# A change to a kernel

A Trainium2 kernel in Tile for eight cores. Each change is traced through the code before it is run; then its result is given, and at the end why.

## The inputs

From the reference program:

~~~python
D_MODEL = 1024
BATCH = 1
SEQ = 1024
DEPTH = 1
DEC_BATCH = 1
DEC_SEQ = 256
PAST_LEN = 128
F32 = jnp.float32
HEAD_DIM = 64
MIX_WIDTH = D_MODEL
N_HEADS_A = MIX_WIDTH // (2 * HEAD_DIM)
WIDTH_A = N_HEADS_A * HEAD_DIM
N_HEADS_B = MIX_WIDTH // (2 * HEAD_DIM)
N_KV_B = N_HEADS_B // 4
WIDTH_B = N_HEADS_B * HEAD_DIM
KV_WIDTH_B = N_KV_B * HEAD_DIM
IN_COLS = 3 * WIDTH_A + WIDTH_B + 2 * KV_WIDTH_B
SPLITS = (WIDTH_A, 2 * WIDTH_A, 3 * WIDTH_A, 3 * WIDTH_A + WIDTH_B, 3 * WIDTH_A + WIDTH_B + KV_WIDTH_B)
DILATED_PATTERNS = ((128, 1), (512, 4), (2048, 16))
ROPE_THETA = 500000.0
ROPE_DIMS_A = HEAD_DIM // 4
AXIAL_THETA = 10000.0
GRID_W = 64
Q_BLOCK = 128
N_GROUPS = 4
EXPERTS_PER_GROUP = 8
N_EXPERTS = N_GROUPS * EXPERTS_PER_GROUP
TOP_K_IN_GROUP = 2
D_EXPERT = D_MODEL // 2
MOE_BLOCK = 128
EPS = 1e-6
NEG = -1e30
kernel_name = 'hybrid_dilated_axial_hmoe_encoder'
_drawn_inputs = setup_float32
def setup_float32(seed: int = 0) -> dict:
    key = jax.random.key(0)
    ks = jax.random.split(key, 26)
    D = D_MODEL
    nrm = jax.random.normal
    return {
        'x_prompt': nrm(ks[0], (BATCH, SEQ, D), F32),
        'x_sample': nrm(ks[1], (DEC_BATCH, DEC_SEQ, D), F32),
        'c_prompt': nrm(ks[2], (BATCH, D), F32),
        'c_sample': nrm(ks[3], (DEC_BATCH, D), F32),
        'ln1_g': 1.0 + 0.05 * nrm(ks[4], (DEPTH, D), F32),
        'ln2_g': 1.0 + 0.05 * nrm(ks[5], (DEPTH, D), F32),
        'w_ada': 0.5 * D ** -0.5 * nrm(ks[6], (DEPTH, D, 6 * D), F32),
        'b_ada': 0.02 * nrm(ks[7], (DEPTH, 6 * D), F32),
        'w_in': D ** -0.5 * nrm(ks[8], (DEPTH, D, IN_COLS), F32),
        'w_out': MIX_WIDTH ** -0.5 * nrm(ks[9], (DEPTH, MIX_WIDTH, D), F32),
        'qn_g': 1.0 + 0.05 * nrm(ks[10], (DEPTH, HEAD_DIM), F32),
        'kn_g': 1.0 + 0.05 * nrm(ks[11], (DEPTH, HEAD_DIM), F32),
        'on_a_g': 1.0 + 0.05 * nrm(ks[12], (DEPTH, WIDTH_A), F32),
        'on_b_g': 1.0 + 0.05 * nrm(ks[13], (DEPTH, WIDTH_B), F32),
        'w_rg': D ** -0.5 * nrm(ks[14], (DEPTH, D, N_GROUPS), F32),
        'b_rg': 0.01 * nrm(ks[15], (DEPTH, N_GROUPS), F32),
        'w_re': D ** -0.5 * nrm(ks[16], (DEPTH, D, N_EXPERTS), F32),
        'b_re': 0.01 * nrm(ks[17], (DEPTH, N_EXPERTS), F32),
        'w1': D ** -0.5 * nrm(ks[18], (DEPTH, N_EXPERTS, D, D_EXPERT), F32),
        'w3': D ** -0.5 * nrm(ks[19], (DEPTH, N_EXPERTS, D, D_EXPERT), F32),
        'w2': D_EXPERT ** -0.5 * nrm(ks[20], (DEPTH, N_EXPERTS, D_EXPERT, D), F32),
        'lnf_g': 1.0 + 0.05 * nrm(ks[21], (D,), F32),
        'w_adaf': 0.5 * D ** -0.5 * nrm(ks[22], (D, 2 * D), F32),
        'b_adaf': 0.02 * nrm(ks[23], (2 * D,), F32),
    }
def setup_float32(seed=0):
    import zlib
    import numpy as np
    out = dict(_drawn_inputs(seed))
    spreads = {}
    factors = {'ln1_g': 4.974,
     'ln2_g': 3.299,
     'qn_g': 8.0,
     'kn_g': 8.0,
     'on_a_g': 4.43,
     'on_b_g': 4.625,
     'b_rg': 37.895,
     'b_re': 8.0}
    for name, (base, spread) in spreads.items():
        noise = np.random.default_rng([zlib.crc32(name.encode()), seed]).standard_normal(out[name].shape)
        drawn = base * np.exp(spread * noise) if base else spread * noise
        out[name] = jnp.asarray(drawn.astype(out[name].dtype))
    for name, factor in factors.items():
        out[name] = (out[name] * factor).astype(out[name].dtype)
    return out
def setup_inputs():
    return {k: jnp.asarray(v).astype(jnp.bfloat16) for k, v in setup_float32(0).items()}
~~~

## The kernel

This version passes the check below. Parts that the changes do not touch are left out, as marked.

~~~python
import numpy as np
import concourse.bass as bass
from concourse import mybir
from concourse.kernels.custom_comms.mesh import (
    tile_mesh_allgather_device as mesh_ag,
    tile_mesh_alltoall_device as mesh_a2a,
)
from concourse.replica_groups import get_dma_mask_from_physical, logical_to_physical_core_id
from concourse.libnrt import PhysicalAddress
F32 = mybir.dt.float32
BF16 = mybir.dt.bfloat16
F16 = mybir.dt.float16
# ... lines 13 to 17 left out
ds = bass.ds
# ... lines 19 to 24 left out
def _tables():
# ... lines 26 to 34 left out
    cc, sc = tab(tok % 64, 32, f(10000.0))
    cb = np.concatenate([cr, cr, cc, cc], -1)
    sb = np.concatenate([-sr, sr, -sc, sc], -1)
    rope = np.concatenate([a.reshape(128, -1) for a in (ca, sa, cb, sb)], 1)
    d = p[:, None] - (np.arange(1920)[None] - 896)
    m = (abs(d) <= 64) * 1 + ((d % 4 == 0) & (abs(d) <= 256)) + ((d % 16 == 0) & (abs(d) <= 1024))
    mask = np.where(m > 0, np.log(np.maximum(m, 1)), -1e30).astype(f)
# ... lines 42 to 50 left out
    for i, q in enumerate((3, 4, 5, 1)):
# ... lines 52 to 55 left out
    misc = np.concatenate([ident, pad, tri, iota, tokid, sel, tsel.reshape(128, 320), fold, p[:, None] // 32 == np.arange(4), p[:, None] % 32 == np.arange(32)], 1).astype(f)
    return misc, rope, mask
def kernel(tc, ins, outs):
    nc = tc.nc
    misc_np, rope_np, mask_np = _tables()
    misc_d = nc.inline_tensor(misc_np, name="misc_tab")
    rope_d = nc.inline_tensor(rope_np, name="rope_tab")
    mask_d = nc.inline_tensor(mask_np, name="mask_tab")
    V, S, G, T = nc.vector, nc.scalar, nc.gpsimd, nc.tensor
    def rsqrt(out, in0, scale, eps):
        V.tensor_scalar(out=out, in0=in0, scalar1=scale, scalar2=eps, op0=ALU.mult, op1=ALU.add)
        S.activation(out=out, in_=out, func=ACT.Sqrt)
        V.reciprocal(out=out, in_=out)
    def newton(y, v, t, eng):
        V.tensor_scalar(out=y.bitcast(I32), in0=v.bitcast(I32), scalar1=1, scalar2=None, op0=ALU.logical_shift_right)
        V.tensor_scalar(out=y.bitcast(I32), in0=y.bitcast(I32), scalar1=-1.0, scalar2=1597463007.0, op0=ALU.mult, op1=ALU.add)
        for _ in range(3):
            if eng is V:
                V.scalar_tensor_tensor(out=t, in0=y, scalar=-0.5, in1=y, op0=ALU.mult, op1=ALU.mult)
                V.tensor_tensor(out=t, in0=t, in1=v, op=ALU.mult)
                V.scalar_tensor_tensor(out=y, in0=t, scalar=1.5, in1=y, op0=ALU.add, op1=ALU.mult)
            else:
                eng.tensor_tensor(out=t, in0=y, in1=y, op=ALU.mult)
                eng.tensor_tensor(out=t, in0=t, in1=v, op=ALU.mult)
                eng.tensor_scalar(out=t, in0=t, scalar1=-0.5, scalar2=1.5, op0=ALU.mult, op1=ALU.add)
                eng.tensor_tensor(out=y, in0=y, in1=t, op=ALU.mult)
    h2all = nc.dram_tensor("h2all", [1280, 1024], F16)
    pbuf = nc.dram_tensor("pbuf", [1408, 1024], BF16)
    from contextlib import ExitStack
    with ExitStack() as top:
        pp = top.enter_context(tc.tile_pool(name="pp", bufs=1))
        ps = top.enter_context(tc.psum_pool(name="ps", bufs=2))
        def ps_s():
            return ps.tile([128, 1024], F32, tag="s", name="ps_s")
        def ps_s3(shape, dt=F32):
            return ps.tile(shape, dt, tag="s", name="ps_s3")
        def ps_t(shape, dt):
            return ps.tile(shape, dt, tag="t", name="ps_t")
        def ps_o(shape, dt=F32):
            return ps.tile(shape, dt, tag="o", name="ps_o")
        qk_cm = tc.tile_pool(name="qk", bufs=1)
# ... lines 97 to 104 stand in the diff
        xT = p1.tile([128, 8, 1280], BF16, name="xT")
        xsrc = [ins["x_prompt"][0][i * 128 : (i + 1) * 128, :] for i in range(8)]
        xsrc += [ins["x_sample"][0][i * 128 : (i + 1) * 128, :] for i in range(2)]
# ... lines 108 to 116 stand in the diff
        def load_mod(q):
            src = w_ada if q < 6 else w_adaf
            base = (q if q < 6 else q - 6) * 1024
            nc.sync.dma_start(out=wa[:, :, q, :], in_=src[:, :, ds(pid * 128 + base, 128)])
# ... lines 121 to 143 stand in the diff
        iotaF = tabs[:, 128:256]
# ... lines 145 to 193 stand in the diff
        V.tensor_scalar_add(cf[:], cf[:], 1.0)
        V.reciprocal(out=cf[:], in_=cf[:])
        V.tensor_mul(cf[:], cf[:], ctv)
        cs4 = pp.tile([128, 8, 4], F16, name="cs4")
        cfv = cf[:].rearrange("p (s k) -> p k s", s=2)
        V.tensor_copy(out=cs4[:, :, 0:2], in_=cfv)
        V.tensor_sub(cs4[:, :, 2:4], cfv, cs4[:, :, 0:2])
        pv = ps_t([128, 24], BF16)
        T.transpose(pv[:], vrow[:], identB[0:24, 0:24])
        vec = pp.tile([128, 24], F32, name="vec")
        V.tensor_copy(out=vec[:], in_=pv[:])
        modc = pp.tile([128, 8, 8, 2], F32, name="modc")
        def do_mod(q0, q1):
            n = q1 - q0
            pm = ps_o([128, n, 4])
            for q in range(n):
                for kc in range(8):
                    T.matmul(pm[:, q, :], lhsT=wa[:, kc, q0 + q, :], rhs=cs4[:, kc, :], start=(kc == 0), stop=(kc == 7))
            ml = pp.tile([128, n, 2], F32, name=f"ml{q0}")
            V.tensor_tensor(out=ml[:], in0=pm[:, :, 0:2], in1=vec[:, q0:q1].unsqueeze(2).to_broadcast([128, n, 2]), op=ALU.add)
            V.tensor_tensor(out=ml[:], in0=pm[:, :, 2:4], in1=ml[:], op=ALU.add)
            pr = ps_o([2 * n, 128])
            T.transpose(pr[:], ml[:].rearrange("p q s -> p (q s)"), identF)
            row = pp.tile([2 * n, 128], F32, name=f"mrow{q0}")
            V.tensor_copy(out=row[:], in_=pr[:])
            allm = p1.tile([2 * n, 8, 128], F32, name=f"mall{q0}")
            mesh_ag(tc, allm[:], row[:], "R a c -> S a R c", replica_groups=RG)
            return allm
        def use_mod(q0, q1, allm):
            n = q1 - q0
            pt = ps_t([128, 8, 2 * n], F32)
            for r in range(8):
                T.transpose(pt[:, r, :], allm[:, r, :], identF[0 : 2 * n, 0 : 2 * n])
            V.tensor_copy(out=modc[:, :, q0:q1, :], in_=pt[:].rearrange("p r (q s) -> p r q s", s=2))
        SH1, SC1, G1, SH2, SC2, G2, SHF, SCF = range(8)
        def gain(q, vo, name):
            t = pp.tile([128, 8, 2], F32, name=name)
            V.scalar_tensor_tensor(
# ... lines 232 to 238 stand in the diff
            for k in range(8):
                T.transpose(pt[:, k, :], xts[i][:, k * 128 : (k + 1) * 128], identB[:])
            V.tensor_copy(out=xT[:, :, i * 128 : (i + 1) * 128], in_=pt[:])
        def x_square(i):
# ... lines 243 to 254 stand in the diff
        cosB = rope[:, 160:800].rearrange("p (t d) -> p t d", d=64)
        sinB = rope[:, 800:1440].rearrange("p (t d) -> p t d", d=64)
# ... lines 257 to 272 stand in the diff
        cosA = rope[:, 0:80].rearrange("p (t d) -> p t d", d=8)
        sinA = rope[:, 80:160].rearrange("p (t d) -> p t d", d=8)
        def qkv_mm(t):
            pq = ps_s()
            for j in range(2):
# ... lines 278 to 285 stand in the diff
            for j in range(2):
                tt = t + j
                V.scalar_tensor_tensor(out=proj[:, tt, :], in0=pq[:, j * 512 : j * 512 + 384], scalar=rx[:, tt : tt + 1], in1=biasb[:, s, :], op0=ALU.mult, op1=ALU.add)
        def rope_calc(t0):
            t1 = t0 + 2
            n = t1 - t0
            xa = proj[:, t0:t1, 0:128].rearrange("p t (g d) -> p t g d", g=2)
            x1, x2 = xa[:, :, :, 0:8], xa[:, :, :, 8:16]
            ca = cosA[:, t0:t1].unsqueeze(2).to_broadcast([128, n, 2, 8])
            sa = sinA[:, t0:t1].unsqueeze(2).to_broadcast([128, n, 2, 8])
            tm = [p1.tile([128, n, 2, 8], F32, tag=f"ra{i}", name="ra") for i in range(4)]
            G.tensor_tensor(out=tm[0][:], in0=x1, in1=ca, op=ALU.mult)
            G.tensor_tensor(out=tm[1][:], in0=x2, in1=sa, op=ALU.mult)
            G.tensor_tensor(out=tm[2][:], in0=x1, in1=sa, op=ALU.mult)
            G.tensor_tensor(out=tm[3][:], in0=x2, in1=ca, op=ALU.mult)
            G.tensor_tensor(out=x1, in0=tm[0][:], in1=tm[1][:], op=ALU.subtract)
            G.tensor_tensor(out=x2, in0=tm[2][:], in1=tm[3][:], op=ALU.add)
            xb = proj[:, t0:t1, 128:256]
            sq = p1.tile([128, n, 128], F32, tag="sq", name="sq")
            S.activation(out=sq[:], in_=xb, func=ACT.Square)
            st = p1.tile([128, n, 2], F32, tag="st", name="st")
            V.tensor_reduce(out=st[:], in_=sq[:].rearrange("p t (g d) -> p t g d", g=2), axis=AX.X, op=ALU.add)
            rsqrt(st[:], st[:], 1.0, 64 * EPS)
            t2 = p1.tile([128, n, 128], F32, tag="t2", name="t2")
            xs = xb.rearrange("p t (h w i) -> p t h w i", h=4, w=2)
            t2v = t2[:].rearrange("p t (h w i) -> p t h w i", h=4, w=2)
            sg = sinG[:, t0:t1].rearrange("p t g (h w i) -> p t (g h) w i", h=2, w=2)
            for w in range(2):
                G.tensor_tensor(out=t2v[:, :, :, w, :], in0=xs[:, :, :, 1 - w, :], in1=sg[:, :, :, w, :], op=ALU.mult)
            V.tensor_tensor(out=sq[:], in0=xb, in1=cosG[:, t0:t1].rearrange("p t g d -> p t (g d)"), op=ALU.mult)
            V.tensor_add(sq[:], sq[:], t2[:])
            V.tensor_tensor(
                out=xb.rearrange("p t (g d) -> p t g d", g=2),
                in0=sq[:].rearrange("p t (g d) -> p t g d", g=2),
                in1=st[:].unsqueeze(3).to_broadcast([128, n, 2, 64]),
                op=ALU.mult,
            )
            pr = proj[:, t0:t1, 0:256].rearrange("p t (h g d) -> p t h g d", h=2, g=2)
            stg = qk.tile([128, n, 2, 3, 2, 64], F16, tag="stg", bufs=2, name="stg")
            for h in range(2):
                q, kk = pr[:, :, h, 0, :], pr[:, :, h, 1, :]
                S.copy(out=stg[:, :, h, 0, 0, :], in_=q)
                S.copy(out=stg[:, :, h, 2, 0, :], in_=kk)
                G.tensor_copy(out=stg[:, :, h, 0, 1, :], in_=stg[:, :, h, 0, 0, :])
                V.tensor_sub(stg[:, :, h, 1, 0, :], q, stg[:, :, h, 0, 0, :])
                V.tensor_sub(stg[:, :, h, 2, 1, :], kk, stg[:, :, h, 2, 0, :])
                G.tensor_copy(out=stg[:, :, h, 1, 1, :], in_=stg[:, :, h, 1, 0, :])
            vv = proj[:, t0:t1, 256:384]
            S.copy(out=vh[:, t0:t1, :], in_=vv)
            rope_calc.last = st
            return stg
        def rope_T(t0, stg):
            t1 = t0 + 2
            for h in range(2):
                pt = ps_t([128, 3, 2, 128], F16)
                for a in range(3):
                    for t in range(2):
                        T.transpose(pt[:, a, t, :], stg[:, t, h, a].rearrange("p c d -> p (c d)"), identH[:])
# ... lines 344 to 380 stand in the diff
        pq = qkv_mm(2)
        qkv_out(2, pq)
        st0 = rope_calc(0)
        for i in range(4, 8):
            x_square(i)
        x_rms(4, 8)
        x_tile(6)
        x_tile(7)
        pq = qkv_mm(4)
        qkv_out(4, pq)
# ... lines 391 to 393 left out
        x_tile(8)
        x_tile(9)
        xown = pp.tile([128, 8, 160], BF16, name="xown")
        nc.sync.dma_start(out=xown[:, :, 0:128], in_=xT[:, :, ds(pid * 128, 128)])
        nc.sync.dma_start(out=xown[:, :, 128:160], in_=xT[:, :, ds(pid * 32 + 1024, 32)])
        fold(1)
        x_square(8)
        x_square(9)
        x_rms(8, 10)
        pq = qkv_mm(6)
        qkv_out(6, pq)
        rope_T(2, st2)
        st4 = rope_calc(4)
        pq = qkv_mm(8)
        qkv_out(8, pq)
        rope_T(4, st4)
        mallH = qk.tile([12, 1024], F16, name="mallH")
        S.copy(out=mallH[:], in_=mall[:].rearrange("a r c -> a (r c)"))
# ... lines 412 to 415 left out
        warm = pp.tile([1, 1], F32, name="warm")
        S.activation(out=warm[:], in_=rope_calc.last[0:1, 0, 0:1], func=ACT.Exp, scale=0.0)
        p1_cm.__exit__(None, None, None)
        def wload(pool, name, inner, e0=0, e1=4, late=None):
            kk = 4096 // inner
            t = pool.tile([128, e1 - e0, kk, inner], BF16, name=f"sb_{name}_{e0}")
            for e in range(e0, e1):
                if late is not None:
                    edge = t[0:64, e - e0].rearrange("p (c k) n -> p c k n", c=4)[:, :, 0, 0:2]
                    tc.keep_in_program_order(G.tensor_copy(out=edge, in_=late[0:64, 0:4, 0:2]))
                src = ins[name][0][e].rearrange("(k p) n -> p k n", p=128)
# ... lines 427 to 437 left out
        nc.sync.dma_start(out=grid[:], in_=misc_d[:, 1115:1151])
        Wst = []
        for h in range(2):
            t = wo.tile([128, 4, 1024], BF16, name=f"Wout{h}")
            src = ins["w_out"][0][h * 512 : (h + 1) * 512, :].rearrange("(r q d) n -> r d q n", q=4, d=16)
# ... lines 443 to 451 left out
        sh2 = pp.tile([128, 2, 8, 2], F16, name="sh2")
        def fold_router():
            awf = at.tile([128, 2, 8, 36], F32, tag="sm", bufs=2, name="awf")
            for s in range(2):
                G.tensor_tensor(out=awf[:, s], in0=Wr[:], in1=a2[:, :, s : s + 1].to_broadcast([128, 8, 36]), op=ALU.mult)
            G.tensor_copy(out=aWr[:, 0], in_=awf[:])
            G.tensor_tensor(out=aWr[:, 1], in0=awf[:], in1=aWr[:, 0], op=ALU.subtract)
            G.tensor_copy(out=sh2[:, 0], in_=modc[:, :, SH2, :])
            G.tensor_tensor(out=sh2[:, 1], in0=modc[:, :, SH2, :], in1=sh2[:, 0], op=ALU.subtract)
        def make_router():
            pc2 = ps_o([2, 36])
            T.matmul(pc2[:], lhsT=onesB[0:1, 0:2], rhs=brow[:], start=True, stop=False)
            for hl in range(2):
                for m in range(8):
                    T.matmul(pc2[:], lhsT=sh2[:, hl, m, :], rhs=Wr[:, m, :], start=False, stop=(hl == 1 and m == 7))
            crow = pp.tile([2, 2, 36], F16, name="crow")
            V.tensor_copy(out=crow[:, 0], in_=pc2[:])
            V.tensor_tensor(out=crow[:, 1], in0=pc2[:], in1=crow[:, 0], op=ALU.subtract)
            pcb = ps_o([128, 2, 36])
            for s in range(2):
                for hl in range(2):
                    T.matmul(pcb[:, s, :], lhsT=selH[:, s * 128 : (s + 1) * 128], rhs=crow[:, hl], start=(hl == 0), stop=(hl == 1))
# ... lines 474 to 478 left out
        G.tensor_copy(out=mallR, in_=mallH[:])
        def make_row(q, eng):
            pt = ps_s()
            for c in range(2):
                T.matmul(pt[0:80, c * 512 : (c + 1) * 512], lhsT=tselH[:, q, :], rhs=mallR[:, c * 512 : (c + 1) * 512], start=True, stop=True)
            if q == 2:
                V.scalar_tensor_tensor(out=rowb[:, q, :], in0=pt[0:80, :], scalar=1.0, in1=lnfb[:], op0=ALU.add, op1=ALU.mult)
            else:
                eng(out=rowb[:, q, :], in_=pt[0:80, :])
# ... lines 488 to 490 left out
        nc.sync.dma_start(out=lnfb[:], in_=ins["lnf_g"].rearrange("(o n) -> o n", o=1).to_broadcast([80, 1024]))
        epsT = late.tile([128, 1], F32, name="epsT")
        G.memset(epsT[:], EPS)
        onesF = at.tile([128, 128], F32, name="onesF")
        G.memset(onesF[:], 1.0)
        class Q:
            def __init__(self, n, h, t0, i, nk):
                self.n, self.h, self.t0, self.i, self.nk, self.L = n, h, t0, i, nk, nk * 128
            def scores(self):
                h, t0, L = self.h, self.t0, self.L
                self.sc = ps_s()
                qt = slice((t0 + self.i) * 128, (t0 + self.i + 1) * 128)
                for c in range(0, L, 512):
                    w = min(512, L - c)
                    kk = slice(t0 * 128 + c, t0 * 128 + c + w)
                    T.matmul(self.sc[:, c : c + w], lhsT=qs[h][:, 0, qt], rhs=qs[h][:, 2, kk], start=True, stop=False)
                    T.matmul(self.sc[:, c : c + w], lhsT=qs[h][:, 1, qt], rhs=qs[h][:, 2, kk], start=False, stop=True)
            def rowmax(self):
# ... lines 509 to 519 left out
                else:
                    self.src = self.sc
                    V.tensor_reduce(out=self.nm[:], in_=self.sc[:, :L], axis=AX.X, op=ALU.max, negate=True)
# ... lines 523 to 528 left out
            def flip(self):
                self.pt = ps_t([128, 8, 128], F16)
                for k in range(self.nk):
                    T.transpose(self.pt[:, k, :], self.p[:, k * 128 : (k + 1) * 128], identH[:])
            def evac(self):
# ... lines 534 to 536 left out
                S.copy(out=b[:], in_=self.pt[:, 5:8])
                self.pT = [a[:, k, :] for k in range(5)] + [b[:, k, :] for k in range(3)]
            def pv(self):
                hs = slice(self.h * 64, self.h * 64 + 64)
                self.po = ps_o([128, 64])
# ... lines 542 to 550 left out
            def send(self):
                pt = ps_o([64, 128])
                T.transpose(pt[:], self.ob[:], identF)
                S.activation(out=osend[self.h][:, self.t0 + self.i, 0:128], in_=pt[:], func=ACT.Copy, scale=gsc[0:64, self.h : self.h + 1])
        class Pair:
            def __init__(self, n, h):
                self.n, self.h = n, h
            def scores(self):
                h = self.h
                self.sc = ps_s()
                kk = slice(1024, 1280)
                for i in range(2):
                    qt = slice(1024 + i * 128, 1152 + i * 128)
                    for a in range(2):
                        T.matmul(self.sc[:, i * 256 : i * 256 + 256], lhsT=qs[h][:, a, qt], rhs=qs[h][:, 2, kk], start=(a == 0), stop=(a == 1))
            def rowmax(self):
                self.nm = at.tile([128, 2], F32, tag="nm2", bufs=2, name="nm2")
                if self.h == 0:
                    mx = at.tile([128, 2], F32, tag="mx2", bufs=1, name="mx2")
                    sm = at.tile([128, 1024], F32, tag="sm", bufs=2, name="sm")
                    for i in range(2):
                        mo, c = 896 - i * 128, slice(i * 256, i * 256 + 256)
                        V.tensor_tensor_reduce(
                            out=sm[:, c], in0=self.sc[:, c], in1=mask[:, mo : mo + 256], scale=1.0, scalar=-3.0e38, op0=ALU.add, op1=ALU.max, accum_out=mx[:, i : i + 1]
# ... lines 575 to 577 left out
                else:
                    self.src = self.sc
                    V.tensor_reduce(out=self.nm[:], in_=self.sc[:, 0:512].rearrange("p (i k) -> p i k", i=2), axis=AX.X, op=ALU.max, negate=True)
            def exp(self):
                self.den = at.tile([128, 2], F32, tag="den2", bufs=2, name="den2")
                self.p = at.tile([128, 1024], F16, tag="p", bufs=3, name="p")
                for i in range(2):
                    c = slice(i * 256, i * 256 + 256)
# ... lines 586 to 588 left out
            def flip(self):
                self.pt = ps_t([128, 8, 128], F16)
                for k in range(4):
                    T.transpose(self.pt[:, k, :], self.p[:, k * 128 : (k + 1) * 128], identH[:])
# ... lines 593 to 595 left out
            def pv(self):
                hs = slice(self.h * 64, self.h * 64 + 64)
                self.po = ps_o([128, 2, 64])
# ... lines 599 to 601 left out
            def norm(self):
                self.ob = at.tile([128, 2, 64], F32, tag="osb2", bufs=2, name="osb2")
                V.tensor_tensor(out=self.ob[:], in0=self.po[:], in1=self.den[:].unsqueeze(2).to_broadcast([128, 2, 64]), op=ALU.mult)
# ... lines 605 to 608 left out
            def send(self):
                pt = ps_o([64, 2, 128])
                for i in range(2):
                    T.transpose(pt[:, i, :], self.ob[:, i, :], identF)
                S.activation(
                    out=osend[self.h][:, :, 128:160], in_=pt[:].rearrange("p i (r t) -> p (i r) t", t=32), func=ACT.Copy, scale=gsc[0:64, self.h : self.h + 1]
                )
        x2T = late.tile([128, 8, 160], F32, name="x2T")
        class P:
            def __init__(self, h):
                self.h = h
            def spread(self):
                self.tail = at.tile([128, 2, 4], F32, tag="tail", bufs=2, name="tail")
                m4 = grid[:, 0:4].unsqueeze(1).to_broadcast([128, 2, 4])
                V.tensor_tensor(out=self.tail[:], in0=m4, in1=sst[self.h][:, 8:10].unsqueeze(2).to_broadcast([128, 2, 4]), op=ALU.mult)
            def gather(self):
                pst = ps_o([8, 160])
# ... lines 626 to 638 left out
                    cc.wait_inc(cc.sems[1], i1, acquire=[self.orec[:]])
            def rms(self):
                pss = ps_o([128, 160])
                T.matmul(pss[:], lhsT=onesF[0:8, :], rhs=self.ssr[:], start=True, stop=True)
                v, ro, t = (at.tile([128, 160], F32, tag=n, name=n) for n in ("rv", "ro", "rt"))
                if self.h:
                    S.activation(out=v[:], in_=pss[:], func=ACT.Sqrt, scale=1.0 / 512, bias=epsT[:])
# ... lines 646 to 652 stand in the diff
                        sh = [128, m1 - m0, c1 - c0]
                        eng.tensor_tensor(
                            out=self.gr[:, m0:m1, c0:c1],
                            in0=modc[:, m0:m1, G1, s : s + 1].to_broadcast(sh),
                            in1=ro[:, c0:c1].unsqueeze(1).to_broadcast(sh),
                            op=ALU.mult,
                        )
            def mm(self, m0, m1, which=None, psum=None):
                which = range(m0, m1) if which is None else which
                if m0 in which:
                    self.pj = (psum or (ps_o if self.h else ps_s3))([128, m1 - m0, 160])
                    self.ms = slice(m0, m1)
# ... lines 665 to 667 left out
            def add(self):
                ms, gr = self.ms, self.gr
                V.tensor_tensor(out=gr[:, ms], in0=self.pj[:], in1=gr[:, ms], op=ALU.mult)
                V.tensor_tensor(out=x2T[:, ms], in0=gr[:, ms], in1=(x2T if self.h else xown)[:, ms], op=ALU.add)
        tiles = [(0, 0, i, 8) for i in range(2)] + [(0,), (1,)] + [(0, 0, i, 8) for i in range(2, 8)] + [(1, 0, i, 8) for i in range(8)]
        tiles = [(Q if len(a) > 1 else Pair)(n, *a) for n, a in enumerate(tiles)]
        N = len(tiles)
        P0, P1 = P(0), P(1)
        ET = mybir.EngineType
        with tc.manual_schedule(engines={ET.PE, ET.Activation, ET.DVE}):
            for j in range(N + 4):
# ... lines 679 to 687 left out
                if j == 9:
                    P0.spread()
                    P1.spread()
                if at_(3):
                    at_(3).pv()
                if at_(0):
                    at_(0).rowmax()
                if at_(1):
                    at_(1).inv()
                if at_(3):
                    at_(3).norm()
# ... lines 699 to 708 stand in the diff
                    cbias = make_router()
                if j == N:
                    P0.mm(0, 3, (0,))
                if j == N + 2:
                    P0.mm(0, 3, (1, 2))
                if j == 13:
                    P0.gather()
                    P0.exchange()
            P1.gather()
            P1.exchange()
            S.activation(out=warm[:], in_=identF[0:1, 0:1], func=ACT.Sqrt)
# ... lines 720 to 726 stand in the diff
            xsq = at.tile([128, 8, 160], BF16, tag="sm", bufs=2, name="xsq")
            x2h = at.tile([128, 8, 160], F16, tag="sm", bufs=2, name="x2h")
            x2la = at.tile([128, 2, 8, 160], F16, name="x2la")
            x2l, x2a = x2la[:, 0], x2la[:, 1]
            part = ps_t([128, 3, 76], F32)
            xqt = xsq[:].rearrange("p m (q t) -> p m t q", t=2)
            def after(m0, m1):
                ms = slice(m0, m1)
                last = m1 == 8
                S.copy(out=x2h[:, ms], in_=x2T[:, ms])
                S.activation(out=xsq[:, ms], in_=x2T[:, ms], func=ACT.Square)
                (V if last else G).tensor_tensor(out=x2l[:, ms], in0=x2T[:, ms], in1=x2h[:, ms], op=ALU.subtract)
            def modulate(m0, m1, eng):
                ms = slice(m0, m1)
                for s, (c0, c1) in enumerate(((0, 128), (128, 160))):
                    eng.tensor_tensor(out=x2a[:, ms, c0:c1], in0=x2T[:, ms, c0:c1], in1=a2[:, ms, s : s + 1].to_broadcast([128, m1 - m0, c1 - c0]), op=ALU.mult)
            def router_mm(g):
                m0, m1 = groups[g]
                def squares():
                    for j in range(2):
                        for m in range(m0, m1):
                            f = dict(start=m == m0, stop=m == m1 - 1)
                            T.matmul(part[:, g, j : j + 1], lhsT=xsq[:, m, j * 32 : j * 32 + 128], rhs=onesB[:, 0:1], **f)
                        for m in range(m0, m1):
                            f = dict(start=m == m0, stop=m == m1 - 1)
                            T.matmul(part[0:80, g, 74 + j : 75 + j], lhsT=xqt[:, m, j, :], rhs=onesB[:, 0:1], **f)
                def logits():
                    n = m1 - m0
                    for j in range(2):
                        i = 0
                        for m, k in [(m, k) for k in (0, 1) for m in range(m0, m1)] + [(m, 2) for m in range(m0, m1)]:
                            a, hl = ((x2h, 0), (x2h, 1), (x2l, 0))[k]
                            T.matmul(part[:, g, 2 + j * 36 : 38 + j * 36], lhsT=a[:, m, j * 32 : j * 32 + 128], rhs=aWr[:, hl, j, m, :], start=(i == 0), stop=(i == 3 * n - 1))
                            i += 1
                if m1 == 8:
                    logits()
                    squares()
                else:
                    squares()
                    logits()
# ... lines 767 to 772 stand in the diff
            modulate(3, 8, V)
            for i in range(3):
                router_mm(i)
            sums, r2 = late.tile([128, 76], F32, name="sums"), late.tile([128, 4], F32, name="r2")
            pl = sums[:, 2:74].rearrange("p (j e) -> p j e", j=2)
            G.memset(r2[:], 1.0)
            V.tensor_reduce(out=sums[:, 0:74], in_=part[:, :, 0:74].rearrange("p g c -> p c g"), axis=AX.X, op=ALU.add)
            V.tensor_reduce(out=sums[0:80, 74:76], in_=part[0:80, :, 74:76].rearrange("p g c -> p c g"), axis=AX.X, op=ALU.add)
# ... lines 781 to 785 left out
            for t in range(2):
                pt = ps.tile([80, 8, 128], F16, tag="s", name="ps_h")
                for m in range(8):
                    T.transpose(pt[:, m, :], hv[:, m, t, :], identH[:])
# ... lines 790 to 800 left out
        nc.sync.dma_start(out=foldF[:], in_=misc_d[:, 971:1115])
        foldB = kp.tile([128, 144], BF16, name="foldB")
        G.tensor_copy(out=foldB[:], in_=foldF[:])
        x2k = kp.tile([80, 2, 1024], F16, name="x2k")
        x2v = x2T[:].rearrange("p m (q t) -> p m t q", t=2)
        def keep_x2(t):
# ... lines 807 to 809 left out
            S.copy(out=x2k[:, t, :], in_=pt[0:80, :])
# ... lines 811 to 819 left out
        wide = lambda a, n: a[:].to_broadcast([128, 2, n])
        router = tc.manual_schedule(engines={ET.PE, ET.Activation, ET.DVE})
        router.__enter__()
        S.activation(out=hrow[:, 0, :], in_=pth[0], func=ACT.Copy, scale=r2[0:80, 2:3])
        S.activation(out=warm[:], in_=identF[0:1, 0:1], func=ACT.Exp)
        for j in range(2):
            V.scalar_tensor_tensor(out=lg[:, j, :], in0=pl[:, j, :], scalar=r2[:, j : j + 1], in1=cbias[:, j, :], op0=ALU.mult, op1=ALU.add)
        V.tensor_reduce(out=gmax[:], in_=gl, axis=AX.X, op=ALU.max)
        V.tensor_tensor(out=gd[:], in0=gl, in1=wide(gmax, 4), op=ALU.subtract)
        S.activation(out=ge[:], in_=gd[:], func=ACT.Exp)
        V.tensor_scalar(out=pen[:], in0=gd[:], scalar1=0.0, scalar2=-1e30, op0=ALU.is_lt, op1=ALU.mult)
        V.tensor_tensor(out=em[:].rearrange("p j (g e) -> p j g e", g=4), in0=el, in1=pen[:].unsqueeze(3).to_broadcast([128, 2, 4, 8]), op=ALU.add)
        V.tensor_tensor(out=hrow[:, 0, :], in0=hrow[:, 0, :], in1=rowb[:, 3, :], op=ALU.add)
        V.tensor_reduce(out=m1[:], in_=em[:], axis=AX.X, op=ALU.max)
        V.tensor_tensor(out=o1[:], in0=em[:], in1=wide(m1, 32), op=ALU.is_equal)
        V.scalar_tensor_tensor(out=em2[:], in0=o1[:], scalar=-2e30, in1=em[:], op0=ALU.mult, op1=ALU.add)
        V.tensor_reduce(out=m2[:], in_=em2[:], axis=AX.X, op=ALU.max)
        V.tensor_sub(dd[:], m2[:], m1[:])
        S.activation(out=e2[:], in_=dd[:], func=ACT.Exp)
        V.tensor_tensor(out=o2[:], in0=em2[:], in1=wide(m2, 32), op=ALU.is_equal)
        V.tensor_reduce(out=gs[:], in_=ge[:], axis=AX.X, op=ALU.add)
        S.activation(out=hrow[:, 1, :], in_=pth[1], func=ACT.Copy, scale=r2[0:80, 3:4])
        V.scalar_tensor_tensor(out=w1g[:], in0=e2[:], scalar=1.0, in1=gs[:], op0=ALU.add, op1=ALU.mult)
        V.reciprocal(out=w1g[:], in_=w1g[:])
        V.tensor_mul(w2g[:], w1g[:], e2[:])
        V.tensor_tensor(out=o1[:], in0=o1[:], in1=wide(w1g, 32), op=ALU.mult)
        V.tensor_tensor(out=o2[:], in0=o2[:], in1=wide(w2g, 32), op=ALU.mult)
        V.tensor_add(o1[:], o1[:], o2[:])
        pg = ps_o([32, 256])
        for j in range(2):
            T.transpose(pg[:, j * 128 : (j + 1) * 128], o1[:, j, :], identF)
        V.tensor_copy(out=gts[:, 0:128], in_=pg[:, 0:128])
        V.tensor_copy(out=gts[:, 128:160], in_=pg[:, 224:256])
        V.tensor_tensor(out=hrow[:, 1, :], in0=hrow[:, 1, :], in1=rowb[:, 3, :], op=ALU.add)
# ... lines 854 to 865 left out
        mkc = pp.tile([128, 10, 4], F16, name="mkc")
        pos = pp.tile([128, 10, 4], F16, name="pos")
        neg = mid.tile([128, 10, 4], F16, name="neg")
        cnt4 = pp.tile([1, 4], F32, name="cnt4")
        cntf = pp.tile([1, 1], F32, name="cntf")
        cnt = pp.tile([1, 1], U32, name="cnt")
# ... lines 872 to 874 left out
        pgt = ps_o([128, 10, 4])
# ... lines 876 to 878 left out
        V.tensor_scalar(out=mkc[:], in0=pgt[:], scalar1=0.0, scalar2=None, op0=ALU.is_gt)
        V.tensor_scalar(out=neg[:], in0=mkc[:], scalar1=-4096.0, scalar2=4096.0, op0=ALU.mult, op1=ALU.add)
        V.tensor_copy(out=tg[:, :, :, 1], in_=pgt[:])
        V.tensor_copy(out=tg[:, :, :, 2], in_=mkc[:])
        pp_ = ps_o([128, 10, 4])
        T.matmul(flat(pp_[:]), lhsT=triH[:], rhs=flat(mkc[:]), start=True, stop=False)
        for j in range(9):
            T.matmul(pp_[:, j + 1 : 10, :], lhsT=onesH[:], rhs=mkc[:, j, :].unsqueeze(1).to_broadcast([128, 9 - j, 4]), start=False, stop=(j == 8))
        V.tensor_tensor(out=pos[:], in0=pp_[:], in1=neg[:], op=ALU.add)
        make_row(0, S.copy)
        place.__exit__(None, None, None)
        mid_cm.__exit__(None, None, None)
        def count():
            pc = ps_t([1, 40], F32)
            T.matmul(pc[:], lhsT=onesH[:, 0:1], rhs=flat(mkc[:]), start=True, stop=True)
            V.tensor_reduce(out=cnt4[:], in_=pc[:].rearrange("p (j e) -> p e j", e=4), axis=AX.X, op=ALU.add)
# ... lines 895 to 1029 left out
        with tc.collective(replica_groups=RG, shared_outs=[y[:] for y in yall], sems=2) as cc:
# ... lines 1031 to 1040 left out
            for t in range(2):
                for arm in tc.SwitchCoreId([ET.Pool], n=128):
# ... lines 1043 to 1047 left out
                    cc.remote_dma(yall[t][:, rank, :], yo[t][:], remote_sem=cc.sems[t], pid=to.pnc, routing_id=to.rid, dma_engine_mask=route(rank))
# ... lines 1049 to 1052 left out
~~~

## The check

Each version is built for the chip and then run in the instruction-level simulator with its race detector on. The run must end, and the outputs must be finite and agree with the reference within bounds. A version can fail by a data race, a semaphore race, a deadlock, NaN or inf, wrong values, a read of memory that it has not written, or a refusal by the build. The simulator fills memory that was never written with NaN and refuses most reads of bytes that still belong to an earlier tile. Tile gives a tile its slot at its first write; tiles of one tag take their slots in the order in which the code first writes them, while other ready work may be reordered; a deadlock over slots is found when the kernel is built.

## Change 1, to the kernel above

~~~diff
--- before.py
+++ after.py
@@ -97,8 +97,8 @@
         qk = qk_cm.__enter__()
         p1_cm = tc.tile_pool(name="p1", bufs=1)
         p1 = p1_cm.__enter__()
+        pid = nc.sync.partition_id()
         misc = pp.tile([128, 129], F32, name="misc")
-        nc.scalar.dma_start(out=misc[:], in_=misc_d[:, 0:129])
         ct = pp.tile([128, 2, 8], BF16, name="ct")
         nc.sync.dma_start(out=ct[:, 0, :], in_=ins["c_prompt"][0].rearrange("(p k) -> p k", k=8))
         nc.sync.dma_start(out=ct[:, 1, :], in_=ins["c_sample"][0].rearrange("(p k) -> p k", k=8))
@@ -108,9 +108,6 @@
         xts = [p1.tile([128, 1024], BF16, name=f"xt{i}") for i in range(10)]
         def load_x(i):
             nc.sync.dma_start(out=xts[i][:], in_=xsrc[i])
-        for i in range(3):
-            load_x(i)
-        pid = nc.sync.partition_id()
         wa = p1.tile([128, 8, 8, 128], BF16, name="wa")
         w_ada = ins["w_ada"][0].rearrange("(p k) n -> p k n", k=8)
         w_adaf = ins["w_adaf"].rearrange("(p k) n -> p k n", k=8)
@@ -121,23 +118,56 @@
         vrow = pp.tile([24, 128], BF16, name="vrow")
         V.memset(vrow[:], 0.0)
         r128 = lambda a: a.rearrange("(r j) -> r j", j=128)
+        nc.sync.dma_start(out=misc[:], in_=misc_d[:, 0:129])
+        load_mod(0)
+        load_mod(1)
         nc.sync.dma_start(out=vrow[0:6, :], in_=ins["b_ada"][0].rearrange("(q n) -> q n", n=1024)[:, ds(pid * 128, 128)])
         nc.sync.dma_start(out=vrow[6:8, :], in_=ins["b_adaf"].rearrange("(q n) -> q n", n=1024)[:, ds(pid * 128, 128)])
-        load_mod(0)
-        load_mod(1)
-        nc.scalar.dma_start(out=vrow[8:16, :], in_=r128(ins["ln1_g"][0]))
-        nc.scalar.dma_start(out=vrow[16:24, :], in_=r128(ins["ln2_g"][0]))
+        nc.sync.dma_start(out=vrow[8:16, :], in_=r128(ins["ln1_g"][0]))
+        nc.sync.dma_start(out=vrow[16:24, :], in_=r128(ins["ln2_g"][0]))
+        load_x(0)
+        load_x(1)
         W = p1.tile([128, 8, 384], BF16, name="W")
         win = ins["w_in"][0].rearrange("(k p) n -> p k n", p=128)
         kv = pid // 4
-        def load_W():
+        def load_W(k0, k1):
             for i, off in enumerate((pid * 64, pid * 64 + 512, pid * 64 + 1536, kv * 64 + 2048, pid * 64 + 1024, kv * 64 + 2176)):
-                nc.sync.dma_start(out=W[:, :, i * 64 : i * 64 + 64], in_=win[:, :, ds(off, 64)])
-        load_W()
-        for i in range(3, 10):
-            load_x(i)
+                nc.sync.dma_start(out=W[:, k0:k1, i * 64 : i * 64 + 64], in_=win[:, k0:k1, ds(off, 64)])
+        load_W(0, 4)
         tabs = p1.tile([128, 842], F32, name="tabs")
-        nc.sync.dma_start(out=tabs[:], in_=misc_d[:, 129:971])
+        rope = p1.tile([128, rope_np.shape[1]], F32, name="rope")
+        gq = p1.tile([128, 2, 64], BF16, name="gq")
+        gown = pp.tile([64, 2], BF16, name="gown")
+        mask = qk.tile([128, 1920], F32, name="mask")
+        Wr = pp.tile([128, 8, 36], BF16, name="Wr")
+        brow = pp.tile([1, 36], BF16, name="brow")
+        zero = p1.tile([128, 1024], BF16, name="zero")
+        def late_loads():
+            for i in range(6):
+                tc.keep_in_program_order(G.memset(W[0:1, 4, i * 64 : i * 64 + 1], 0.0))
+            load_W(4, 8)
+            load_x(2)
+            load_x(3)
+            nc.sync.dma_start(out=tabs[:], in_=misc_d[:, 129:971])
+            nc.sync.dma_start(out=rope[:], in_=rope_d[:, :])
+            nc.sync.dma_start(out=gq[:, 0, :], in_=ins["qn_g"][0:1, :].to_broadcast([128, 64]))
+            nc.sync.dma_start(out=gq[:, 1, :], in_=ins["kn_g"][0:1, :].to_broadcast([128, 64]))
+            for i in range(4, 8):
+                load_x(i)
+            for q in range(2, 8):
+                load_mod(q)
+            load_x(8)
+            load_x(9)
+            for h, name in enumerate(("on_a_g", "on_b_g")):
+                nc.sync.dma_start(out=gown[:, h : h + 1], in_=ins[name][0][ds(pid * 64, 64)].rearrange("(j o) -> j o", o=1))
+            nc.sync.dma_start(out=mask[:], in_=mask_d[:, :])
+            nc.sync.dma_start(out=Wr[:, :, 0:4], in_=ins["w_rg"][0].rearrange("(k p) n -> p k n", p=128))
+            nc.sync.dma_start(out=Wr[:, :, 4:36], in_=ins["w_re"][0].rearrange("(k p) n -> p k n", p=128))
+            nc.sync.dma_start(out=brow[:, 0:4], in_=ins["b_rg"][:, :])
+            nc.sync.dma_start(out=brow[:, 4:36], in_=ins["b_re"][:, :])
+            G.memset(zero[:], 0.0)
+            for i in range(11):
+                nc.sync.dma_start(out=pbuf[i * 128 : (i + 1) * 128, :], in_=zero[:])
         identF = misc[:, 0:128]
         padF = misc[:, 128:129]
         triF = tabs[:, 0:128]
@@ -145,49 +175,27 @@
         tokidF = tabs[:, 256:266]
         selF = tabs[0:2, 266:522]
         tselF = tabs[0:12, 522:842]
-        gown = pp.tile([64, 2], BF16, name="gown")
-        for h, name in enumerate(("on_a_g", "on_b_g")):
-            nc.sync.dma_start(out=gown[:, h : h + 1], in_=ins[name][0][ds(pid * 64, 64)].rearrange("(j o) -> j o", o=1))
-        gsc = pp.tile([65, 2], F32, name="gsc")
-        G.memset(gsc[:], 1.0)
-        G.tensor_copy(out=gsc[0:64, :], in_=gown[:])
-        rope = p1.tile([128, rope_np.shape[1]], F32, name="rope")
-        nc.sync.dma_start(out=rope[:], in_=rope_d[:, :])
-        gq = p1.tile([128, 2, 64], BF16, name="gq")
-        nc.sync.dma_start(out=gq[:, 0, :], in_=ins["qn_g"][0:1, :].to_broadcast([128, 64]))
-        nc.sync.dma_start(out=gq[:, 1, :], in_=ins["kn_g"][0:1, :].to_broadcast([128, 64]))
-        for q in range(2, 8):
-            load_mod(q)
-        mask = qk.tile([128, 1920], F32, name="mask")
-        nc.sync.dma_start(out=mask[:], in_=mask_d[:, :])
-        Wr = pp.tile([128, 8, 36], BF16, name="Wr")
-        nc.sync.dma_start(out=Wr[:, :, 0:4], in_=ins["w_rg"][0].rearrange("(k p) n -> p k n", p=128))
-        nc.sync.dma_start(out=Wr[:, :, 4:36], in_=ins["w_re"][0].rearrange("(k p) n -> p k n", p=128))
-        brow = pp.tile([1, 36], BF16, name="brow")
-        nc.sync.dma_start(out=brow[:, 0:4], in_=ins["b_rg"][:, :])
-        nc.sync.dma_start(out=brow[:, 4:36], in_=ins["b_re"][:, :])
-        zero = p1.tile([128, 1024], BF16, name="zero")
-        tc.keep_in_program_order(G.memset(zero[:], 0.0))
-        for i in range(11):
-            nc.sync.dma_start(out=pbuf[i * 128 : (i + 1) * 128, :], in_=zero[:])
         identB = pp.tile([128, 128], BF16, name="identB")
         V.tensor_copy(out=identB[:], in_=identF)
         identH = pp.tile([128, 128], F16, name="identH")
         V.tensor_copy(out=identH[:], in_=identF)
+        gsc = pp.tile([64, 2], F32, name="gsc")
         triH = pp.tile([128, 128], F16, name="triH")
-        G.tensor_copy(out=triH[:], in_=triF)
         iotaH = pp.tile([128, 128], F16, name="iotaH")
-        G.tensor_copy(out=iotaH[:], in_=iotaF)
         onesH = pp.tile([128, 128], F16, name="onesH")
-        G.memset(onesH[:], 1.0)
         onesB = pp.tile([128, 128], BF16, name="onesB")
-        G.memset(onesB[:], 1.0)
         selH = pp.tile([2, 256], F16, name="selH")
-        V.tensor_copy(out=selH[:], in_=selF)
         tselH = pp.tile([12, 4, 80], F16, name="tselH")
-        G.tensor_copy(out=tselH[:].rearrange("p q t -> p (q t)"), in_=tselF)
         tg = pp.tile([128, 10, 4, 3], F16, name="tg")
-        G.tensor_copy(out=tg[:, :, :, 0], in_=tokidF.unsqueeze(2).to_broadcast([128, 10, 4]))
+        def late_constants():
+            G.tensor_copy(out=gsc[:], in_=gown[:])
+            G.tensor_copy(out=triH[:], in_=triF)
+            G.tensor_copy(out=iotaH[:], in_=iotaF)
+            G.memset(onesH[:], 1.0)
+            G.memset(onesB[:], 1.0)
+            G.tensor_copy(out=selH[:], in_=selF)
+            G.tensor_copy(out=tselH[:].rearrange("p q t -> p (q t)"), in_=tselF)
+            G.tensor_copy(out=tg[:, :, :, 0], in_=tokidF.unsqueeze(2).to_broadcast([128, 10, 4]))
         cf = pp.tile([128, 16], F32, name="cf")
         ctv = ct[:].rearrange("p s k -> p (s k)")
         S.activation(out=cf[:], in_=ctv, func=ACT.Exp, scale=-1.0)
@@ -232,7 +240,6 @@
                 out=t[:], in0=modc[:, :, q, :], scalar=1.0, in1=vec[:, vo : vo + 8].unsqueeze(2).to_broadcast([128, 8, 2]), op0=ALU.add, op1=ALU.mult
             )
             return t
-        V.tensor_scalar_mul(W[:, :, 0:64], W[:, :, 0:64], 0.125)
         ssq = pp.tile([128, 10], F32, name="ssq")
         def x_tile(i):
             pt = ps_t([128, 8, 128], BF16)
@@ -243,12 +250,12 @@
             junk = p1.tile([128, 1024], BF16, tag="sq", name="junk")
             S.activation(out=junk[:], in_=xts[i][:], func=ACT.Square, accum_out=ssq[:, i : i + 1])
         aWh = p1.tile([128, 2, 8, 384], F16, name="aWh")
-        aWl = p1.tile([128, 2, 8, 384], BF16, name="aWl")
+        aWl = p1.tile([128, 2, 8, 256], BF16, name="aWl")
         def fold(s):
             for kc in range(8):
                 sc = a1[:, kc, s : s + 1]
                 S.activation(out=aWh[:, s, kc, :], in_=W[:, kc, :], func=ACT.Copy, scale=sc)
-                V.scalar_tensor_tensor(out=aWl[:, s, kc, :], in0=W[:, kc, :], scalar=sc, in1=aWh[:, s, kc, :], op0=ALU.mult, op1=ALU.subtract)
+                V.scalar_tensor_tensor(out=aWl[:, s, kc, :], in0=W[:, kc, 0:256], scalar=sc, in1=aWh[:, s, kc, 0:256], op0=ALU.mult, op1=ALU.subtract)
         rx = pp.tile([128, 10], F32, name="rx")
         def x_rms(c0, c1):
             rsqrt(rx[:, c0:c1], ssq[:, c0:c1], 1.0 / 1024, EPS)
@@ -257,16 +264,17 @@
         cosG = p1.tile([128, 10, 2, 64], F32, name="cosG")
         sinG = p1.tile([128, 10, 2, 64], F32, name="sinG")
         gqf = p1.tile([128, 2, 64], F32, name="gqf")
-        V.tensor_copy(out=gqf[:, 0, :], in_=gq[:, 0, :])
-        V.tensor_scalar_mul(gqf[:, 1, :], gq[:, 1, :], 8.0)
         gsw = p1.tile([128, 2, 64], F32, name="gsw")
         gv = gqf[:].rearrange("p g (h w i) -> p (g h) w i", h=2, w=2)
         sv = gsw[:].rearrange("p g (h w i) -> p (g h) w i", h=2, w=2)
-        V.tensor_copy(out=sv[:, :, 0, :], in_=gv[:, :, 1, :])
-        V.tensor_copy(out=sv[:, :, 1, :], in_=gv[:, :, 0, :])
-        for g in range(2):
-            G.tensor_tensor(out=cosG[:, :, g, :], in0=cosB, in1=gqf[:, g, :].unsqueeze(1).to_broadcast([128, 10, 64]), op=ALU.mult)
-            G.tensor_tensor(out=sinG[:, :, g, :], in0=sinB, in1=gsw[:, g, :].unsqueeze(1).to_broadcast([128, 10, 64]), op=ALU.mult)
+        def rope_gains():
+            V.tensor_copy(out=gqf[:, 0, :], in_=gq[:, 0, :])
+            V.tensor_scalar_mul(gqf[:, 1, :], gq[:, 1, :], 8.0)
+            V.tensor_copy(out=sv[:, :, 0, :], in_=gv[:, :, 1, :])
+            V.tensor_copy(out=sv[:, :, 1, :], in_=gv[:, :, 0, :])
+            for g in range(2):
+                G.tensor_tensor(out=cosG[:, :, g, :], in0=cosB, in1=gqf[:, g, :].unsqueeze(1).to_broadcast([128, 10, 64]), op=ALU.mult)
+                G.tensor_tensor(out=sinG[:, :, g, :], in0=sinB, in1=gsw[:, g, :].unsqueeze(1).to_broadcast([128, 10, 64]), op=ALU.mult)
         proj = p1.tile([128, 10, 384], F32, name="proj")
         qs = [qk.tile([128, 3, 1280], F16, name=f"qs_{h}") for h in range(2)]
         vh = qk.tile([128, 10, 128], F16, name="vh")
@@ -278,8 +286,11 @@
                 tt = t + j
                 s = 0 if tt < 8 else 1
                 for kc in range(8):
-                    T.matmul(pq[:, j * 512 : j * 512 + 384], lhsT=xT[:, kc, tt * 128 : (tt + 1) * 128], rhs=aWh[:, s, kc, :], start=(kc == 0), stop=False)
-                    T.matmul(pq[:, j * 512 : j * 512 + 384], lhsT=xT[:, kc, tt * 128 : (tt + 1) * 128], rhs=aWl[:, s, kc, :], start=False, stop=(kc == 7))
+                    parts = [(aWh[:, s, kc, :], 384), (aWl[:, s, kc, :], 256)]
+                    for i, (w, n) in enumerate(parts if kc < 7 else parts[::-1]):
+                        T.matmul(
+                            pq[:, j * 512 : j * 512 + n], lhsT=xT[:, kc, tt * 128 : (tt + 1) * 128], rhs=w, start=(kc == 0 and i == 0), stop=(kc == 7 and i == 1)
+                        )
             return pq
         def qkv_out(t, pq):
             s = 0 if t < 8 else 1
@@ -344,37 +355,46 @@
                 (S.copy if h else V.tensor_copy)(out=qs[h][:, :, t0 * 128 : t1 * 128], in_=pt[:].rearrange("p a t q -> p a (t q)"))
         order = tc.manual_schedule(engines={mybir.EngineType.PE})
         order.__enter__()
-        for i in range(3):
+        for i in range(2):
             x_tile(i)
             x_square(i)
         mall0 = do_mod(0, 2)
-        x_tile(3)
-        x_square(3)
-        x_rms(0, 4)
+        late_loads()
         use_mod(0, 2, mall0)
         a1 = gain(SC1, 8, "a1")
-        shh = pp.tile([128, 8, 2], F16, name="shh")
-        shl = pp.tile([128, 8, 2], F16, name="shl")
-        V.tensor_copy(out=shh[:], in_=modc[:, :, SH1, :])
-        V.tensor_sub(shl[:], modc[:, :, SH1, :], shh[:])
-        pb = ps_o([2, 384])
-        k = 0
-        for cs in (shh, shl):
-            for kc in range(8):
-                T.matmul(pb[:], lhsT=cs[:, kc, :], rhs=W[:, kc, :], start=(k == 0), stop=(k == 15))
-                k += 1
-        brh = pp.tile([2, 384], F16, name="brh")
-        brl = pp.tile([2, 384], F16, name="brl")
-        V.tensor_copy(out=brh[:], in_=pb[:])
-        V.tensor_sub(brl[:], pb[:], brh[:])
+        sh4 = pp.tile([128, 8, 4], F16, name="sh4")
+        V.tensor_copy(out=sh4[:, :, 0:2], in_=modc[:, :, SH1, :])
+        V.tensor_sub(sh4[:, :, 2:4], modc[:, :, SH1, :], sh4[:, :, 0:2])
+        for c in (slice(0, 4), slice(4, 8)):
+            V.tensor_scalar_mul(W[:, c, 0:64], W[:, c, 0:64], 0.125)
         fold(0)
         pq = qkv_mm(0)
+        pbc = ps_o([128, 3, 4])
+        for c in range(3):
+            for kc in range(8):
+                T.matmul(pbc[:, c, :], lhsT=W[:, kc, c * 128 : (c + 1) * 128], rhs=sh4[:, kc, :], start=(kc == 0), stop=(kc == 7))
+        bc = pp.tile([128, 3, 2], F32, name="bc")
+        bhl = pp.tile([128, 2, 3, 2], F16, name="bhl")
+        V.tensor_copy(out=bc[:], in_=pbc[:, :, 0:2])
+        V.tensor_tensor(out=bc[:], in0=pbc[:, :, 2:4], in1=bc[:], op=ALU.add)
+        V.tensor_copy(out=bhl[:, 0], in_=bc[:])
+        V.tensor_sub(bhl[:, 1], bc[:], bhl[:, 0])
         biasb = p1.tile([128, 2, 384], F32, name="biasb")
         for s in range(2):
             pbb = ps_o([128, 384])
-            T.matmul(pbb[:], lhsT=selH[:, s * 128 : (s + 1) * 128], rhs=brh[:], start=True, stop=False)
-            T.matmul(pbb[:], lhsT=selH[:, s * 128 : (s + 1) * 128], rhs=brl[:], start=False, stop=True)
+            for c in range(3):
+                for hl in range(2):
+                    T.matmul(
+                        pbb[:, c * 128 : (c + 1) * 128], lhsT=bhl[:, hl, c, s : s + 1].to_broadcast([128, 128]), rhs=identH[:], start=(hl == 0), stop=(hl == 1)
+                    )
             S.copy(out=biasb[:, s, :], in_=pbb[:])
+        x_rms(0, 2)
+        for i in range(2, 4):
+            x_tile(i)
+            x_square(i)
+        x_rms(2, 4)
+        rope_gains()
+        late_constants()
         qkv_out(0, pq)
         x_tile(4)
         x_tile(5)
@@ -646,7 +666,7 @@
                     V.reciprocal(out=ro[:], in_=v[:])
                 else:
                     V.tensor_scalar(out=v[:], in0=pss[:], scalar1=1.0 / 512, scalar2=EPS, op0=ALU.mult, op1=ALU.add)
-                    newton(ro[:], v[:], t[:], V)
+                    newton(ro[:], v[:], t[:], G)
                 self.gr = at.tile([128, 8, 160], F32, tag="gr", name="gr")
                 for m0, m1, eng in ((0, 3, V if self.h else G), (3, 8, G)):
                     for s, (c0, c1) in enumerate(((0, 128), (128, 160))):
@@ -699,10 +719,10 @@
                 if at_(4):
                     at_(4).send()
                     at_(4).square()
-                if j == 16:
-                    P0.rms()
                 if at_(1):
                     at_(1).flip()
+                if j == 15:
+                    P0.rms()
                 if j == 3:
                     fold_router()
                 if j == 8:
@@ -720,7 +740,6 @@
             P0.add()
             P0.mm(3, 6)
             P0.add()
-            make_row(3, S.copy)
             P0.mm(6, 8, psum=ps_o)
             P0.add()
             P1.rms()
@@ -767,6 +786,8 @@
             groups = ((0, 3), (3, 6), (6, 8))
             for i, g in enumerate(groups):
                 P1.mm(*g)
+                if i == 0:
+                    make_row(3, S.copy)
                 P1.add()
                 after(*g)
             modulate(0, 3, G)
~~~

### Trace

**Step 1. Hunks in order.**
- 97: `pid` moves up; the `misc` load leaves the scalar queue.
- 108: the early `load_x` of tiles 0 to 2 goes.
- 121: loads are reordered; `load_W(k0, k1)` loads halves of `W`; `late_loads()` holds `load_W(4, 8)`, `tabs`, `rope`, `gq`, `gown`, `mask`, `Wr`, `brow`, `zero`, the `pbuf` stores, x tiles 2 to 9, mods 2 to 7, and six one-element memsets of `W`.
- 145: `late_constants()` is created; `gsc` shrinks from 65 to 64 rows.
- 232: the scaling of `W` by 0.125 moves.
- 243: `aWl` has 256 columns.
- 257: `rope_gains()` is created.
- 278: `qkv_mm` uses uneven widths.
- 344: the bias is computed as columns (`sh4`, `pbc`, `bc`, `bhl`) and broadcast by matmul.
- 646 and 699: the Newton steps of `P0` go to `G`; `P0.rms` moves to j == 15, after `flip`.
- 720 and 767: `make_row(3, S.copy)` moves behind `P1.mm(0, 3)`.

**Step 2. First reads of moved loads.** `late_loads()` is called after `mall0 = do_mod(0, 2)`. Before that call, the printed code needs `misc` (for `identB`, `identH`, `identF`), `ct`, `vrow`, x tiles 0 and 1, and `wa` for q 0 and 1. Each is loaded ahead by `nc.sync.dma_start(out=misc[:]...)`, `load_mod(0)`, `load_mod(1)`, `load_x(0)`, `load_x(1)` and four `vrow` loads. `vrow` rows 0:6, 6:8, 8:16 and 16:24 make 24, which is what the transpose into `pv` reads. `identF` and `tselF` are only views made earlier; a view reads nothing.

Do `onesB`, `onesH`, `selH` or `tselH` have a reader before `late_constants()`? The old reader `lhsT=selH[...]` in the bias loop is gone, and the new loop uses `identH`. The remaining printed readers are in `make_router`, `make_row`, the router and the counting, all later. `rope_gains()` comes before `rope_calc(0)`, the first reader of `cosG` and `sinG`. Every name has a writer ahead of its reader.

**Step 3. `gsc`.** Printed readers take `gsc[0:64, ...]`, and `G.tensor_copy(out=gsc[:], in_=gown[:])` now writes 64 by 2 from 64 by 2. No printed line touches row 64, so the removed memset has no printed reader. Lines left out could hold other uses; none is assumed.

**Step 4. `W` halves.** `load_W(0, 4)` writes kc 0 to 3 of all six 64-column blocks. The memsets write `W[0:1, 4, i*64]` for i = 0..5, one element in each block of the upper half. `load_W(4, 8)` then writes kc 4 to 7 including those elements, a write after write on the same tile which Tile orders. Could a zero survive? The DMA is traced after the memset and covers it, so no. The scaling takes slices 0:4 and 4:8, each element once, after the loads and before `fold(0)`. `pbc`, also after the scaling, uses the same scaled Q columns as the old bias did.

Could the gate form a cycle? The memset follows the mesh exchange, which needs `row`, hence `wa` q 0 and 1 and `vrow`; none of those waits on late loads. `use_mod` and `fold(0)` come later. No cycle can be drawn from the printed lines.

**Step 5. `qkv_mm`.** For kc = 0: `aWh` at 384 columns with start true, then `aWl` at 256. For kc = 3: both without start. For kc = 7 the list is reversed: `aWl` at 256, then `aWh` at 384 with stop at i == 1. The start covers all 384 columns, so the narrower adds land on set bits, and the last instruction covers the full width. j = 0 and 1 lie 512 fp32 apart, separate 2 KiB banks. `aWl` is written from `W[:, kc, 0:256]` and `aWh[:, s, kc, 0:256]`, matching shapes.

The V columns 256:384 lose the low part. Their weights now have fp16 rounding, and `vh` stores the values in fp16 anyway. The effect is a comparable small rounding, though it can move a near tie in the router slightly.

**Step 6. Bias.** `sh4` has hi in 0:2 and lo in 2:4. `pbc[:, c, :]` for c = 0, 1, 2 is [128, 4], eight matmuls per group, in one bank. Does the start of c = 1 damage c = 0? The PSUM page of the Trainium skill states that the first matmul clears bits, not data, over the whole bank; group c = 0 has finished adding, so its sums stay. `bc` adds cols 0:2 and 2:4 with one PSUM input per Vector instruction. `bc[p, c, s]` is the bias of column c*128+p.

For `pbb`, the stationary operand is `bhl[:, hl, c, s:s+1].to_broadcast([128, 128])`, K = 128, M = 128, and `identH` is moving, N = 128. Output[m, n] is the sum over k of b[k] I[k, n] = b[n], on every partition. Is a column step of 0 allowed for the stationary operand? The TensorE page gives the fast load's column step range as -1,023 to 1,024, which includes 0. Three 128-column groups fill 384 fp32, 1536 bytes, one bank; each hl pair closes before the next starts. Dtypes are F16 with F16 here, and BF16 with F16 in `pbc`, which the chip's fp32 accumulation takes; `do_mod` forms the same mix.

**Step 7. PSUM slots and PE order at the start.** PE is manually ordered. `qkv_mm(0)` holds one "s" slot until `qkv_out(0, pq)`. Between them tag "o" serves `pbc`, `pbb`, `pbb`: the third needs `pbc` released, whose readers are the two Vector ops on `bc`, depending only on PE work already issued. x tiles 2 and 3 use "t", drained by Vector copies. `qkv_out(0)` needs `rx[:, 0:2]`, written by `x_rms(0, 2)`, and `biasb`; both precede. `qkv_out(2)` needs columns 2 and 3, from `x_rms(2, 4)`. Tag "sq" sees `junk` for 0 to 3 before the first `sq` of `rope_calc(0)`, as each is short-lived. No slot wait closes on itself.

**Step 8. `P0.rms`.** Tile n = 9 is the last of head 0; `send` runs at j = 13, before `P0.gather()` in that trip. At j = 15 the exchange has been issued, and PE waits on its arrival. `pss` takes an "o" slot after `po` (tile 12) and the `send` tile (11); `po` is released by `norm`, earlier in trip 15. Vector's read of `pss` is issued in that same trip, so later `pv` tiles get slots.

Does `newton(..., G)` touch PSUM from `G`? `y`, `v`, `t` are `ro`, `rv`, `rt` in SBUF; `pss` is read by Vector. The bit tricks remain on `V`. The loop body uses `tensor_tensor` and an immediate `tensor_scalar` on fp32. The GPSIMD page warns that consecutive Pool instructions are no barrier between cores; these are elementwise over the same partitions, and Tile adds the waits. The formula y(1.5 - 0.5 v y²) equals the old one. `gr` and P1's `rv` come after in dependency order.

**Step 9. `make_row(3)`.** It takes an "s" slot after P0's "s" products, which `P0.add()` has read. Its `S.copy` writes `rowb[:, 3]`, first read in the router's `hrow` adds. `P1.mm(0, 3)` output sits in "o", kept until `P1.add()`, and nothing between takes "o". Closed.

**Step 10. Forecast.** No fault was followed to a failure. The riskiest new access is the gated upper half of `W` read by the scaling and `fold(0)`; `load_W(4, 8)`, traced after the memsets and before both, closes it. The residual risk lies in `gsc` row 64 in unseen lines and in the dropped low part for V. The version is expected to pass.

Verdict before the run: it passes the check (chance of passing: 86 in 100).

### Result

The version passed the check.

## Why change 1 passed

A near version read memory that it had not written, or went out of bounds:

~~~text
concourse.bass_interp.WorkerFailure: Worker process crashed during simulation: 1 (exit code 1), 2 (exit code 1), 3 (exit code 1), 4 (exit code 1), 5 (exit code 1), 6 (exit code 1), 7 (exit code 1), 8 (exit code 1)
Worker 1 raised RuntimeError: Attempt to read data for sbuf tensor zero_149 (id: 29) accessed memory that's uninitialized
(The other workers' errors are in this exception's `raised`, and on stderr.)
~~~

From that version to this one:

~~~diff
--- before.py
+++ after.py
@@ -166,4 +166,5 @@
             nc.sync.dma_start(out=brow[:, 0:4], in_=ins["b_rg"][:, :])
             nc.sync.dma_start(out=brow[:, 4:36], in_=ins["b_re"][:, :])
+            G.memset(zero[:], 0.0)
             for i in range(11):
                 nc.sync.dma_start(out=pbuf[i * 128 : (i + 1) * 128, :], in_=zero[:])
@@ -188,5 +189,4 @@
         tg = pp.tile([128, 10, 4, 3], F16, name="tg")
         def late_constants():
-            G.memset(zero[:], 0.0)
             G.tensor_copy(out=gsc[:], in_=gown[:])
             G.tensor_copy(out=triH[:], in_=triF)
~~~

The version holds because each load moved into `late_loads()` still has its writer traced ahead of its reader. The place that could most easily have broken is the zero fill of `pbuf`. `zero` is a tile in `p1`, and the loop `nc.sync.dma_start(out=pbuf[i * 128 : (i + 1) * 128, :], in_=zero[:])` reads all of it eleven times. In this version `G.memset(zero[:], 0.0)` stands directly before that loop, inside the same function.

The near version kept the memset as the first line of `late_constants()`. The code calls `late_loads()` just after `mall0 = do_mod(0, 2)`, and `late_constants()` only after `rope_gains()`. There the DMAs were traced first and had no earlier write of `zero` to depend on; the memset became a later write. The message names exactly that tile: `sbuf tensor zero_149` "accessed memory that's uninitialized".

The deciding rule comes from the message and the check's text: a DMA that reads never-written bytes of an SBUF tile is refused. Tile takes dependencies from the order in which accesses are traced, so it cannot make a read wait for a write that comes after it. In the kernel before the change, `tc.keep_in_program_order(G.memset(zero[:], 0.0))` stood ahead of the same loop. The new memset drops that wrapper; the write-before-read dependency still holds it.

On a chip. No chip run of this version is shown, and a pass in the simulator leaves that open.

The trace in hindsight. The forecast was right, but the access that the near version broke was never closed. Step 1 lists `zero` among the late loads; step 2 then ends "Every name has a writer ahead of its reader" without quoting the memset of `zero` or its eleven readers. The conclusion is true, unproved for that name. Step 10 chose the gated half of `W` as riskiest.

Step 8's count holds: the list puts two `Pair` entries at n = 2 and 3, so the last tile of head 0 is n = 9, and it reaches `at_(4)` at j = 13, before `P0.gather()` in that trip; at j = 15 `pv` is at tile 12 and `send` at tile 11, as written. One slip is in step 2: its list of early loads leaves out the two of `ct`, which are printed ahead of `late_loads()` as well. No conclusion of a step is false.

Steps 3 and 10 left `gsc` row 64 to unseen lines; the pass settles that and the dropped low part for V, for these inputs.

To carry over. When loads and constants are moved into functions called later, list the calls in order and, for every tile that a moved DMA reads, find its first write ahead of that call, memsets included.
